# A change to a kernel

A Trainium2 kernel in raw Bass. Each change is traced through the code before it is run; then its result is given, and at the end why.

## The inputs

From the reference program:

~~~python
D_MODEL = 1024
BATCH = 1
SEQ = 512
DEPTH = 2
N_A_LAYERS = DEPTH // 2
N_B_LAYERS = DEPTH - N_A_LAYERS
DEEPNORM_ALPHA = (2 * DEPTH) ** 0.25
DEEPNORM_BETA = (8 * DEPTH) ** -0.25
LN_EPS = 1e-5
RMS_EPS = 1e-6
GDN_HEADS = 8
GDN_DK = 128
GDN_DV = 128
GDN_CONV = 4
GDN_CHUNK = 64
GDN_QK = GDN_HEADS * GDN_DK
GDN_V = GDN_HEADS * GDN_DV
GDN_IN = 2 * GDN_QK + 2 * GDN_V + 2 * GDN_HEADS
MLA_HEADS = 16
MLA_NOPE = 64
MLA_ROPE = 32
MLA_V = 64
MLA_KV_RANK = 256
MLA_Q_RANK = 384
MLA_QBLOCK = 128
ROPE_THETA = 10000.0
PEER_HEADS = 8
PEER_NKEYS = 128
PEER_N = PEER_NKEYS * PEER_NKEYS
PEER_DQ = 256
PEER_DHALF = PEER_DQ // 2
PEER_TOPK = 16
PEER_TOKEN_BLOCK = 512
kernel_name = 'yoco_gdn_mla_peer_deepnorm'
~~~

The reference program's inputs, by name, type and shape:

~~~text
x: float32 [1, 512, 1024]
positions: int32 [1, 512]
a_w_in: float32 [1, 1024, 4112]
a_conv_w: float32 [1, 4, 3072]
a_a_log: float32 [1, 8]
a_dt_bias: float32 [1, 8]
a_norm_g: float32 [1, 128]
a_w_out: float32 [1, 1024, 1024]
kv_w_a: float32 [1024, 288]
kv_norm_g: float32 [256]
kv_w_uk: float32 [256, 1024]
kv_w_uv: float32 [256, 1024]
b_w_qa: float32 [1, 1024, 384]
b_q_norm_g: float32 [1, 384]
b_w_qb: float32 [1, 384, 1536]
b_w_out: float32 [1, 1024, 1024]
peer_w_q: float32 [2, 1024, 2048]
peer_sub_keys: float32 [2, 8, 2, 128, 128]
peer_u: float32 [2, 16384, 1024]
peer_v: float32 [2, 16384, 1024]
ln_g: float32 [2, 2, 1024]
ln_b: float32 [2, 2, 1024]
~~~

## The kernel

This version passes the check below. Parts that the changes do not touch are left out, as marked.

~~~python
import math
from contextlib import ExitStack
import concourse.bass as bass
import concourse.mybir as mybir
F32 = mybir.dt.float32
F32R = mybir.dt.float32r
U32 = mybir.dt.uint32
I32 = mybir.dt.int32
ALU = mybir.AluOpType
ACT = mybir.ActivationFunctionType
AX = mybir.AxisListType
P = 128
SEQ = 512
TT = SEQ // P
D = 1024
KC = D // P
BANK = 512
HALVES = D // BANK
# ... lines 19 to 22 left out
HEADS = 8
NKEYS = 128
TOPK = 16
SETS = 2 * HEADS
NEG = -3.0e38
class Chain:
    def __init__(self, eng, sem, before=0, alone=None):
        self.eng, self.sem, self.before, self.count, self.alone = eng, sem, before, 0, alone
    def link(self, ins):
# ... lines 32 to 34 left out
        if self.alone is not None:
            self.eng.sem_inc(self.alone, 1)
    def end(self, count):
        assert self.count == count, self.count
def starts_at_one(eng, *sems):
    for sem in sems:
        eng.sem_inc(sem, 1)
# ... lines 42 to 52 left out
    def sb(self, name, shape, dt=F32):
        return self.ctx.enter_context(self.nc.sbuf_tensor(f"{self.name}_{name}", shape, dt))
    def ps(self, name, shape, dt=F32):
        return self.ctx.enter_context(self.nc.psum_tensor(f"{self.name}_{name}", shape, dt))
    def sem(self, name):
        self.sems.append(self.nc.alloc_semaphore(name=f"{self.name}_{name}"))
        return self.sems[-1]
    def block(self):
        return self.nc.Block()
def make_constants(nc, c):
    with Stage(nc, "const") as s:
        zeroed, made, itoa, copied = s.sem("zeroed"), s.sem("made"), s.sem("iota"), s.sem("copied")
        iota_i = s.sb("iota_i", [P, P], I32)
        with s.block() as block:
            @block.gpsimd
            def _(pool):
                nc.gpsimd.memset(c["ident"][:], 0.0).then_inc(zeroed, 1)
                nc.gpsimd.memset(c["ones"][:], 1.0).then_inc(zeroed, 1)
                nc.gpsimd.iota(iota_i[:], pattern=[[1, P]], base=0, channel_multiplier=0).then_inc(itoa, 1)
                pool.wait_ge(zeroed, 2)
# ... lines 73 to 90 left out
            def _(dve):
                dve.wait_ge(itoa, 1)
                nc.vector.tensor_copy(c["iota"][:], iota_i[:]).then_inc(copied, 1)
                dve.wait_ge(made, 6)
                dve.wait_ge(copied, 1)
def transpose_tokens(nc, c, h, hT):
    with Stage(nc, f"t{nc.next_id()}") as s:
        flipped, taken = s.sem("flipped"), s.sem("taken")
        bank = [s.ps(f"bank{i}", [P, BANK]) for i in range(2)]
        with s.block() as block:
            @block.tensor
            def _(pe):
                for k in range(KC):
                    if k >= 2:
                        pe.wait_ge(taken, k - 1)
                    for t in range(TT):
                        last = nc.tensor.transpose(bank[k % 2][:, t * P:(t + 1) * P], h[:, t, k * P:(k + 1) * P],
                                                   c["ident"][:])
                    last.then_inc(flipped, 1)
            @block.vector
            def _(dve):
                for k in range(KC):
                    dve.wait_ge(flipped, k + 1)
                    nc.vector.tensor_copy(hT[:, k, :], bank[k % 2][:]).then_inc(taken, 1)
                dve.wait_ge(taken, KC)
def peer_select(nc, c, name, hT, w_q, sub_keys, giT):
    SLABS = SETS * P // BANK
    PER = BANK // P
    with Stage(nc, name) as s:
# ... lines 120 to 123 left out
        masked = s.sb("masked", [P, TT, NKEYS])
# ... lines 125 to 136 left out
        hot = s.sb("hot", [P, HEADS, TOPK * TOPK])
# ... lines 138 to 143 left out
        logits, expd, picked, turned, done = s.sem("logits"), s.sem("expd"), s.sem("picked"), s.sem("turned"), s.sem("done")
        qps = [s.ps(f"qps{i}", [P, SEQ]) for i in range(2)]
        sps = [s.ps(f"sps{i}", [P, TT, NKEYS]) for i in range(2)]
# ... lines 147 to 150 left out
        with s.block() as block:
            @block.sync
            def _(sp):
                sp.dma_start(keys[:], sub_keys.rearrange("h p n d -> n (h p) d")).then_inc(load_k, 16)
                with sp.Fori(0, SLABS // 2) as i:
                    for b in range(2):
                        sp.wait_ge(projected, i * ROUND1 + 1)
                        sp.dma_start(wslab[b][:], wq_v[bass.ds(2 * i + b, 1)]).then_inc(load_w[b], 16)
            @block.tensor
            def _(pe):
# ... lines 161 to 169 left out
                with pe.Fori(0, SLABS // 2) as i:
                    def score(n):
                        pe.wait_ge(qready, i * ROUND1 + n + 1)
                        pe.wait_ge(ranked, i * ROUND1 + n + 1)
                        for t in range(TT):
                            last = nc.tensor.matmul(sps[n % 2][:, t, :], qT[n % 2][:, t * P:(t + 1) * P],
                                                    keysT[:, bass.ds(i * ROUND1 + n, 1), :], start=True, stop=True)
# ... lines 177 to 188 left out
                with pe.Fori(0, TT) as i:
# ... lines 190 to 194 left out
            def _(act):
                for q in range(SETS // 4):
                    act.wait_ge(kflip, q + 1)
                    nc.scalar.copy(keysT[:, 4 * q:4 * q + 4, :], tps[:]).then_inc(ktaken, 1)
                with act.Fori(0, SLABS // 2) as i:
                    for n in range(ROUND1):
                        act.wait_ge(projected, i * ROUND1 + n + 2)
                        if n >= 2:
                            act.wait_ge(scored, i * ROUND1 + n - 1)
                        nc.scalar.copy(qT[n % 2][:], qps[n % 2][:]).then_inc(qready, 1)
                with act.Fori(0, TT) as i:
                    act.wait_ge(logits, i + 1)
                    nc.scalar.activation(picks[:, 0, :], picks[:, 0, :], ACT.Exp).then_inc(expd, 1)
            @block.vector
            def _(dve):
                nc.vector.memset(mass[:], 0.0).then_inc(ranked, 2)
                PER_SET = 5
                with dve.Fori(0, SLABS // 2) as i:
                    ch = Chain(dve, chain, i * (ROUND1 * PER_SET), passed)
                    for n in range(ROUND1):
                        sc, e = sps[n % 2], i * ROUND1 + n
                        dve.wait_ge(scored, e + 1)
                        dve.sem_inc(passed, 1)
# ... lines 218 to 230 left out
                        ch.link(nc.vector.tensor_copy(val[:, bass.ds(e, 1), :, :], best[:].unsqueeze(1)))
                        nc.vector.tensor_copy(num[:, bass.ds(e, 1), :, :], besti[:].unsqueeze(1)).then_inc(ranked, 1)
# ... lines 233 to 235 left out
                with dve.Fori(0, TT) as i:
                    ch = Chain(dve, chain, SETS * PER_SET + i * PER_TILE, passed)
                    nc.vector.tensor_copy(valt[:].unsqueeze(2), val[:, :, bass.ds(i, 1), :])
                    ch.link(nc.vector.tensor_copy(numt[:].unsqueeze(2), num[:, :, bass.ds(i, 1), :]))
# ... lines 240 to 242 left out
                    hot4 = hot[:].rearrange("p h (a b) -> p h a b", a=TOPK)
                    for hh in range(HEADS):
                        last = nc.vector.tensor_tensor(cand4[:, hh],
                                                       v4[:, hh, 0].unsqueeze(2).broadcast_to([P, TOPK, TOPK]),
                                                       v4[:, hh, 1].unsqueeze(1).broadcast_to([P, TOPK, TOPK]), ALU.add)
# ... lines 248 to 253 left out
                        last = nc.vector.match_replace(candm[:, hh, :], top[:, hh, 0:8], cand[:, hh, :], NEG)
                    ch.link(last)
                    for hh in range(HEADS):
                        last = nc.vector.max(top[:, hh, 8:16], candm[:, hh, :])
                    ch.link(last)
                    for hh in range(HEADS):
                        last = nc.vector.max_index(topi[:, hh, 8:16], top[:, hh, 8:16], candm[:, hh, :])
                    ch.link(last)
                    g3 = picks[:, 0, :].rearrange("p (h k) -> p h k", k=TOPK)
                    last = nc.vector.tensor_tensor(g3, top[:], top[:, :, 0:1].broadcast_to([P, HEADS, TOPK]), ALU.subtract)
                    last.then_inc(logits, 1)
                    for side, (op, k) in enumerate(((ALU.logical_shift_right, 4), (ALU.bitwise_and, 15))):
                        ch.link(nc.vector.tensor_scalar(digit[:], topi[:].rearrange("p h k -> p (h k)"), k, None, op))
                        ch.link(nc.vector.tensor_copy(digitf[:], digit[:]))
                        ch.link(nc.vector.tensor_tensor(hot[:].rearrange("p h (k a) -> p (h k) a", a=TOPK),
                                                        digitf[:].unsqueeze(2).broadcast_to([P, HEADS * TOPK, TOPK]),
                                                        c["iota"][:, 0:TOPK].unsqueeze(1).broadcast_to([P, HEADS * TOPK, TOPK]),
                                                        ALU.is_equal))
                        for hh in range(HEADS):
                            last = nc.vector.tensor_tensor(hot4[:, hh], hot4[:, hh],
                                                           n4[:, hh, side].unsqueeze(1).broadcast_to([P, TOPK, TOPK]), ALU.mult)
                        ch.link(last)
                        ch.link(nc.vector.tensor_reduce(picks[:, 1 + side, :], hot[:].rearrange("p h (k a) -> p (h k) a", a=TOPK),
                                                        axis=AX.X, op=ALU.add))
                    dve.wait_ge(expd, i + 1)
                    ch.link(nc.vector.tensor_reduce(mass[:], g3, axis=AX.X, op=ALU.add))
                    ch.link(nc.vector.reciprocal(mass[:], mass[:]))
                    last = nc.vector.tensor_tensor(g3, g3, mass[:].unsqueeze(2).broadcast_to([P, HEADS, TOPK]), ALU.mult)
                    last.then_inc(picked, 1)
                    dve.wait_ge(turned, i + 1)
                    nc.vector.tensor_copy(giT[:, :, bass.ds(i * P, P)], gps[:]).then_inc(done, 1)
# ... lines 285 to 345 stand in the diff
    BLOCKS = NKEYS
    GROUP = 4
    OUTS = TT * HALVES
    with Stage(nc, name) as s:
        hTh, hTl = s.sb("hTh", [P, KC, SEQ], F32R), s.sb("hTl", [P, KC, SEQ], F32R)
        u = [s.sb(f"u{i}", [P, D]) for i in range(GROUP)]
        v = [s.sb(f"v{i}", [P, D]) for i in range(GROUP)]
        vh = [s.sb(f"vh{i}", [P, D], F32R) for i in range(GROUP)]
        vl = [s.sb(f"vl{i}", [P, D], F32R) for i in range(GROUP)]
        g = [s.sb(f"g{i}", [P, SEQ]) for i in range(GROUP)]
        uTh = [s.sb(f"uTh{i}", [P, KC, P], F32R) for i in range(2)]
        uTl = [s.sb(f"uTl{i}", [P, KC, P], F32R) for i in range(2)]
        act_h = [s.sb(f"acth{i}", [P, SEQ], F32R) for i in range(GROUP)]
        act_l = [s.sb(f"actl{i}", [P, SEQ], F32R) for i in range(GROUP)]
        gel = [s.sb(f"gel{i}", [P, SEQ]) for i in range(2)]
        eased = s.sb("eased", [P, 1])
        tps = [s.ps(f"tps{i}", [P, BANK]) for i in range(2)]
        hps = [s.ps(f"hps{i}", [P, SEQ]) for i in range(2)]
        ops = [s.ps(f"ops{i}", [P, BANK]) for i in range(4)]
        load_u = [s.sem(f"load_u{i}") for i in range(GROUP)]
        load_v = [s.sem(f"load_v{i}") for i in range(GROUP)]
        load_g = [s.sem(f"load_g{i}") for i in range(GROUP)]
        flip, u_high, u_low = s.sem("flip"), s.sem("u_high"), s.sem("u_low")
        v_high, v_low = s.sem("v_high"), s.sem("v_low")
        hid, gelued, gated, gated_high, gated_low = (s.sem(n) for n in ("hid", "gelued", "gated", "gated_high", "gated_low"))
        summed, added = s.sem("summed"), s.sem("added")
        h_high, h_low = s.sem("h_high"), s.sem("h_low")
        u_v = u_tab.rearrange("(b p) d -> b p d", p=P)
        v_v = v_tab.rearrange("(b p) d -> b p d", p=P)
        ROUND = 2 * GROUP
        f32 = lambda ap: ap.bitcast(F32)
        rows = lambda ap: ap.rearrange("p k n -> p (k n)")
        with s.block() as block:
            @block.sync
            def _(sp):
                with sp.Fori(0, BLOCKS // ROUND) as i:
                    for b in range(ROUND):
                        at = i * ROUND + b
                        sp.wait_ge(gated, i * ROUND + b - GROUP + 2 if b >= GROUP else i * ROUND + 1)
                        sp.dma_start(u[b % GROUP][:], u_v[bass.ds(at, 1)]).then_inc(load_u[b % GROUP], 16)
                        sp.dma_start(g[b % GROUP][:], gates[:, bass.ds(at, 1), :]).then_inc(load_g[b % GROUP], 16)
                        sp.wait_ge(v_low, i * ROUND + b - GROUP + 2 if b >= GROUP else i * ROUND + 1)
                        sp.dma_start(v[b % GROUP][:], v_v[bass.ds(at, 1)]).then_inc(load_v[b % GROUP], 16)
            @block.tensor
            def _(pe):
                starts_at_one(pe, flip, summed)
                pe.wait_ge(h_low, 1)
                with pe.Fori(0, BLOCKS // ROUND) as i:
                    def flip_block(b):
                        pe.wait_ge(load_u[b % GROUP], 16 * (2 * i + b // GROUP + 1))
                        pe.wait_ge(u_low, 2 * (i * ROUND + b) + 1)
                        for half in range(2):
                            for j in range(4):
                                k = 4 * half + j
                                last = nc.tensor.transpose(tps[half][:, j * P:(j + 1) * P], u[b % GROUP][:, k * P:(k + 1) * P],
                                                           c["ident"][:])
                            last.then_inc(flip, 1)
                    for grp in range(2):
# ... lines 404 to 417 left out
                        for part in range(OUTS // 4):
                            for x in range(GROUP):
# ... lines 420 to 423 left out
                                for o in range(4):
                                    t, half = (4 * part + o) // HALVES, (4 * part + o) % HALVES
                                    if x == 0:
                                        pe.wait_ge(added, i * 2 * OUTS + grp * OUTS + 4 * part + o + OUTS - 3)
                                    for n, (lhsT, rhs) in enumerate(((act_h, vh), (act_h, vl), (act_l, vh))):
                                        last = nc.tensor.matmul(ops[o][:], lhsT[x][:, t * P:(t + 1) * P],
                                                                rhs[x][:, half * BANK:(half + 1) * BANK],
# ... lines 431 to 434 left out
            def _(act):
                nc.scalar.copy(rows(hTh[:]), rows(hT[:])).then_inc(h_high, 1)
                with act.Fori(0, BLOCKS // ROUND) as i:
                    def split_u(b):
                        for half in range(2):
                            act.wait_ge(flip, 2 * (i * ROUND + b) + half + 2)
                            if b >= 2 and half == 0:
                                act.wait_ge(hid, i * ROUND + b - 1)
                            nc.scalar.copy(rows(uTh[b % 2][:, 4 * half:4 * half + 4, :]), tps[half][:]).then_inc(u_high, 1)
                    def gated_part(b):
                        act.wait_ge(gated, i * ROUND + b + 2)
                        nc.scalar.copy(act_h[b % GROUP][:], gel[b % 2][:]).then_inc(gated_high, 1)
                    for grp in range(2):
                        if grp == 0:
                            split_u(0)
                        for x in range(GROUP):
# ... lines 451 to 453 left out
                            nc.scalar.copy(vh[x][:], v[x][:]).then_inc(v_high, 1)
# ... lines 455 to 464 left out
            def _(pool):
                starts_at_one(pool, v_low)
                with pool.Fori(0, BLOCKS // ROUND) as i:
                    for b in range(ROUND):
                        pool.wait_ge(v_high, i * ROUND + b + 1)
                        x = b % GROUP
                        nc.gpsimd.tensor_tensor(vl[x][:], v[x][:], f32(vh[x][:]), ALU.subtract).then_inc(v_low, 1)
            @block.vector
            def _(dve):
# ... lines 474 to 477 left out
                with dve.Fori(0, BLOCKS // ROUND) as i:
                    def split_u(b):
                        for half in range(2):
                            dve.wait_ge(u_high, 2 * (i * ROUND + b) + half + 1)
                            if b >= 2 and half == 0:
                                dve.wait_ge(hid, i * ROUND + b - 1)
                            nc.vector.tensor_tensor(rows(uTl[b % 2][:, 4 * half:4 * half + 4, :]), tps[half][:],
                                                    f32(rows(uTh[b % 2][:, 4 * half:4 * half + 4, :])),
                                                    ALU.subtract).then_inc(u_low, 1)
                    for grp in range(2):
# ... lines 488 to 499 left out
                        for o in range(OUTS):
                            dve.wait_ge(summed, (2 * i + grp) * OUTS + o + 2)
                            dve.wait_ge(added, (2 * i + grp) * OUTS + o + 1)
                            t, half = o // HALVES, o % HALVES
                            nc.vector.tensor_tensor(acc[:, t, half * BANK:(half + 1) * BANK],
                                                    acc[:, t, half * BANK:(half + 1) * BANK], ops[o % 4][:],
# ... lines 506 to 509 left out
def gdn_project(nc, c, name, xT, w_in, conv_w, qkvT, z, logits):
    SLABS = GDN_QKV * P // BANK
    PER = BANK // P
    ROUND = 2 * PER
    with Stage(nc, name) as s:
# ... lines 515 to 526 left out
        with s.block() as block:
            @block.sync
            def _(sp):
                sp.dma_start(taps[0:CONV * GDN_QKV, :], conv_w.rearrange("j (t c) -> (j t) c", c=P)).then_inc(load_taps, 16)
                with nc.allow_non_contiguous_dma(reason="sixteen columns"):
                    sp.dma_start(wtail[:], w_in[:, (SLABS + 2) * BANK:].rearrange("(k p) n -> p k n", p=P)).then_inc(load_taps, 16)
                with sp.Fori(0, SLABS // 2) as i:
                    for b in range(2):
                        sp.wait_ge(projected, i * ROUND + 1)
                        sp.dma_start(wslab[b][:], w_v[bass.ds(2 * i + b, 1)]).then_inc(load_w[b], 16)
                for b in range(2):
                    sp.wait_ge(projected, SLABS * PER + 1)
                    sp.dma_start(wslab[b][:], w_v[SLABS + b]).then_inc(load_z[b], 16)
            @block.tensor
            def _(pe):
# ... lines 542 to 545 left out
                with pe.Fori(0, SLABS // 2) as i:
# ... lines 547 to 573 left out
            def _(dve):
# ... lines 575 to 578 left out
                with dve.Fori(0, SLABS // 2) as i:
                    ch = Chain(dve, mixed, i * (ROUND * (CONV - 1)))
                    for n in range(ROUND):
                        at = i * ROUND + n
                        src, dst = pp[n % 4], conv[n % 2]
                        dve.wait_ge(projected, at + 2)
                        dve.wait_ge(silued, at + 1)
                        def tap(j):
                            return tapsT[:, bass.ds(at + j * GDN_QKV, 1)]
# ... lines 588 to 596 left out
            def _(act):
                act.wait_ge(taps_ready, 1)
                nc.scalar.copy(conv[1][:, 0:1], tapsT[:, 0:1]).then_inc(silued, 2)
                with act.Fori(0, SLABS // 2) as i:
                    for n in range(ROUND):
                        at = i * ROUND + n
                        act.wait_ge(convolved, at + 5)
                        nc.scalar.activation(qkvT[:, bass.ds(at, 1), :], conv[n % 2][:].unsqueeze(1), ACT.Silu).then_inc(silued, 1)
                for n in range(2 * TT):
                    act.wait_ge(zmade, n + 1)
                    nc.scalar.activation(z[:, n % TT, (n // TT) * BANK:(n // TT + 1) * BANK], pp[n % 4][:],
                                         ACT.Silu).then_inc(ztaken, 1)
                act.wait_ge(zmade, 2 * TT + 1)
                nc.scalar.copy(logits[:], pp[0][:, 0:TT * 16].rearrange("p (t n) -> p t n", t=TT)).then_inc(ztaken, 1)
                act.wait_ge(ztaken, 2 * TT + 1)
def gdn_normalize(nc, c, name, qkvT):
    GROUP = 4
    with Stage(nc, name) as s:
# ... lines 615 to 621 left out
        with s.block() as block:
            @block.scalar
            def _(act):
                starts_at_one(act, rooted)
                act.wait_ge(ready, 2)
                for part, mul in ((0, float(P)), (1, 1.0)):
                    with act.Fori(0, rounds // 2) as i:
                        base = (i + part * (rounds // 2)) * GROUP
                        for n in range(GROUP):
                            act.wait_ge(summed, base + 1)
                            nc.scalar.activation(sq[n][:].unsqueeze(1), qkvT[:, bass.ds(base + n, 1), :], ACT.Square).then_inc(squared, 1)
                        for n in range(GROUP):
                            act.wait_ge(summed, base + n + 2)
                            act.wait_ge(scaled, base + 1)
                            nc.scalar.activation(rt[n][:], total[n][:], ACT.Sqrt, bias=eps[part][:], scale=mul).then_inc(rooted, 1)
            @block.tensor
            def _(pe):
                starts_at_one(pe, summed)
                with pe.Fori(0, rounds) as i:
                    for n in range(GROUP):
                        pe.wait_ge(squared, i * GROUP + n + 1)
                        pe.wait_ge(rooted, i * GROUP + 1)
                        nc.tensor.matmul(total[n][:], c["ones"][:], sq[n][:], start=True, stop=True).then_inc(summed, 1)
            @block.vector
            def _(dve):
                starts_at_one(dve, scaled)
                nc.vector.memset(eps[0][:], P * RMS_EPS).then_inc(ready, 1)
                nc.vector.memset(eps[1][:], RMS_EPS).then_inc(ready, 1)
                with dve.Fori(0, rounds) as i:
                    for n in range(GROUP):
                        dve.wait_ge(rooted, i * GROUP + n + 2)
                        nc.vector.reciprocal(rt[n][:], rt[n][:]).then_inc(halved, 1)
                    for n in range(GROUP):
                        dve.wait_ge(halved, i * GROUP + n + 1)
                        at = qkvT[:, bass.ds(i * GROUP + n, 1), :]
                        nc.vector.tensor_tensor(at, at, rt[n][:].unsqueeze(1), ALU.mult).then_inc(scaled, 1)
                dve.wait_ge(scaled, rounds * GROUP + 1)
def gdn_gates(nc, c, name, logits, a_log, dt_bias, gate):
    H = GDN_HEADS
    with Stage(nc, name) as s:
# ... lines 662 to 665 left out
        wide = lambda ap: ap.unsqueeze(1).broadcast_to([P, TT, H])
        flat = lambda ap: ap.rearrange("p t h -> p (t h)")
        with s.block() as block:
            @block.sync
            def _(sp):
                sp.dma_start(arow[:], a_log.broadcast_to([P, H])).then_inc(load, 16)
                sp.dma_start(brow[:], dt_bias.broadcast_to([P, H])).then_inc(load, 16)
# ... lines 673 to 688 left out
                ch.link(nc.vector.tensor_copy(flat(gate["last"][:]), sums[:, 1, :]))
# ... lines 690 to 693 left out
            def _(act):
                act.wait_ge(load, 32)
                nc.scalar.activation(arow[:], arow[:], ACT.Exp).then_inc(acted, 1)
                nc.scalar.activation(gate["beta"][:], logits[:, :, 0:H], ACT.Exp, scale=-1.0).then_inc(acted, 1)
                act.wait_ge(chain, 3)
                nc.scalar.activation(e[:], t[:], ACT.Exp).then_inc(acted, 1)
                act.wait_ge(acted, 3)
                nc.scalar.activation(e[:], e[:], ACT.Ln, bias=c["ones"][:, 0:1]).then_inc(acted, 1)
                act.wait_ge(chain, 12)
                nc.scalar.activation(gate["exp"][:], gate["sum"][:], ACT.Exp).then_inc(acted, 1)
                nc.scalar.activation(gate["last"][:], gate["last"][:], ACT.Exp).then_inc(acted, 1)
                nc.scalar.activation(gate["rest"][:], gate["rest"][:], ACT.Exp).then_inc(acted, 1)
            @block.tensor
            def _(pe):
                pe.wait_ge(chain, 9)
                nc.tensor.matmul(sums[:, 0, :], c["upper"][:], flat(gate["g"][:]), start=True, stop=True)
                nc.tensor.matmul(sums[:, 1, :], c["ones"][:], flat(gate["g"][:]), start=True, stop=True).then_inc(summed, 1)
# ... lines 711 to 718 left out
def gdn_recur(nc, c, name, qkvT, gate, o):
    G = 2
    H, C = GDN_HEADS, TT
# ... lines 722 to 726 left out
    with Stage(nc, name) as s:
# ... lines 728 to 735 left out
        bank = [[s.ps(f"bank{j}_{k}", [P, C, P]) for k in range(8 // G)] for j in range(G)]
        pe_done, act_done, dve_done = s.sem("pe_done"), s.sem("act_done"), s.sem("dve_done")
        ident4 = c["ident"][:].unsqueeze(1).broadcast_to([P, C, P])
        block4 = c["block16"][:].unsqueeze(1).broadcast_to([P, C, P])
        lower4 = c["lower"][:].unsqueeze(1).broadcast_to([P, C, P])
        strict4 = c["strict"][:].unsqueeze(1).broadcast_to([P, C, P])
        def ps(step, j):
            return bank[j][PE_STEPS.names.index(step) % len(bank[j])]
        with s.block() as block:
            @block.tensor
            def _(pe):
                starts_at_one(pe, pe_done)
                with pe.Fori(0, H // G) as i:
# ... lines 749 to 776 left out
                    each("qk", of("kS"), lambda j, n: qkvT[:, bass.ds(i * G + j, 1), n * P:(n + 1) * P],
# ... lines 778 to 818 left out
            def _(act):
                starts_at_one(act, act_done)
                with act.Fori(0, H // G) as i:
# ... lines 822 to 830 left out
                    def copy(step):
                        do(step, lambda j: nc.scalar.copy(b[step][j][:], ps(step, j)[:]), pes=[step])
                    act.wait_ge(pe_done, PE_STEPS.rounds(i))
                    act.wait_ge(dve_done, DVE_STEPS.rounds(i))
                    do("gB", lambda j: nc.scalar.copy(b["gB"][j][:], gate["g"][:, :, bass.ds(i * G + j, 1)].broadcast_to([P, C, P])))
                    for part, step in ((1, "kS"), (2, "vS")):
                        do(step, lambda j: nc.scalar.copy(b[step][j][:].rearrange("p n t -> p (n t)").unsqueeze(1),
                                                          qkvT[:, bass.ds(i * G + j + part * H, 1), :]))
                    do("dec", lambda j: nc.scalar.activation(b["gap"][j][:], b["gap"][j][:], ACT.Exp, scale=-1.0), dves=["gap"])
                    do("expRow", lambda j: nc.scalar.activation(b["expRow"][j][:], ps("row", j)[:], ACT.Exp), pes=["row"])
                    do("decMT", lambda j: nc.scalar.copy(b["decMT"][j][:], ps("decT", j)[:]), pes=["decT"])
                    do("U", lambda j: nc.scalar.copy(b["U"][j][:], ps("LT", j)[:]), pes=["LT"])
                    copy("L2")
                    do("L4", lambda j: nc.scalar.copy(b["L4"][j][:], ps("L4", j)[:]), pes=["L4"])
                    copy("L8")
                    copy("YT")
                    copy("N")
                    copy("N2")
                    copy("N4T")
                    do("wT", lambda j: nc.scalar.mul(b["wT"][j][:], ps("wT", j)[:], -1.0), pes=["wT"])
                    for n in range(C):
                        do(f"v{n}", lambda j: nc.scalar.copy(b["vnew"][j][:, n, :], ps(f"v{n}", j)[:, 0, :]), pes=[f"v{n}"])
                        do(f"o{n}", lambda j: nc.scalar.copy(o[:, n, bass.ds((i * G + j) * P, P)], ps(f"o{n}", j)[:, 0, :]), pes=[f"o{n}"])
                act.wait_ge(act_done, ACT_STEPS.rounds(H // G))
            @block.vector
            def _(dve):
                starts_at_one(dve, dve_done)
                with dve.Fori(0, H // G) as i:
# ... lines 859 to 867 left out
                    def col(m, j):
                        return gate[m][:, :, bass.ds(i * G + j, 1)].broadcast_to([P, C, P])
                    tt = nc.vector.tensor_tensor
                    def gaps(j):
                        for n in range(C):
                            last = nc.vector.tensor_scalar(b["gap"][j][:, n, :], ps("row", j)[:, n, :],
                                                           gate["sum"][:, n, bass.ds(i * G + j, 1)], 0.0, ALU.subtract, ALU.max)
                        return last
                    def lows(j):
                        for n in range(C):
                            last = nc.vector.scalar_tensor_tensor(b["L"][j][:, n, :], ps("kk", j)[:, n, :],
                                                                  gate["beta"][:, n, bass.ds(i * G + j, 1)],
# ... lines 880 to 883 left out
                    do("qg", lambda j: tt(b["qg"][j][:].rearrange("p n t -> p (n t)").unsqueeze(1),
                                          qkvT[:, bass.ds(i * G + j, 1), :],
                                          b["expRow"][j][:].rearrange("p n t -> p (n t)").unsqueeze(1), ALU.mult), acts=["expRow"])
# ... lines 887 to 907 left out
                    for n in range(1, C):
                        do(f"s{n}", lambda j: nc.vector.scalar_tensor_tensor(
                            state[j][:], state[j][:], gate["last"][:, n, bass.ds(i * G + j, 1)], ps(f"s{n}", j)[:, 0, :],
                            ALU.mult, ALU.add), pes=[f"s{n}", f"o{n}"], dves=[f"s{n - 1}"])
                dve.wait_ge(dve_done, DVE_STEPS.rounds(H // G))
def gdn_gate_out(nc, c, name, o, z, norm_g):
    H, L = GDN_HEADS, TT * GDN_HEADS
    with Stage(nc, name) as s:
# ... lines 916 to 922 left out
        with s.block() as block:
            @block.sync
            def _(sp):
                sp.dma_start(grow[:], norm_g.broadcast_to([P, P])).then_inc(load, 16)
            @block.vector
            def _(dve):
                ch = Chain(dve, chain)
                ch.link(nc.vector.memset(eps[:], RMS_EPS))
                ch.link(nc.vector.tensor_tensor(sq[:], o3, o3, ALU.mult))
                ch.link(nc.vector.tensor_reduce(ss[:], sq[:], axis=AX.X, op=ALU.add))
                dve.wait_ge(rooted, 1)
                ch.link(nc.vector.reciprocal(ss[:], ss[:]))
                ch.link(nc.vector.tensor_tensor(o3, o3, ss[:].unsqueeze(2).broadcast_to([P, L, P]), ALU.mult))
                dve.wait_ge(load, 16)
                ch.link(nc.vector.tensor_tensor(o3, o3, grow[:].unsqueeze(1).broadcast_to([P, L, P]), ALU.mult))
                ch.link(nc.vector.tensor_tensor(o3, o3, z3, ALU.mult))
            @block.scalar
            def _(act):
                act.wait_ge(chain, 3)
                nc.scalar.activation(ss[:], ss[:], ACT.Sqrt, bias=eps[:], scale=1.0 / P).then_inc(rooted, 1)
def project_out(nc, c, name, oT, w_out, h):
    with Stage(nc, name) as s:
        w = s.sb("w", [P, KC, D])
        bank = [s.ps(f"bank{i}", [P, BANK]) for i in range(4)]
        load, made, added = s.sem("load"), s.sem("made"), s.sem("added")
        with s.block() as block:
            @block.sync
            def _(sp):
                sp.dma_start(w[:], w_out.rearrange("(k p) n -> p k n", p=P)).then_inc(load, 16)
            @block.tensor
            def _(pe):
                pe.wait_ge(load, 16)
                for n in range(TT * HALVES):
                    t, half = n // HALVES, n % HALVES
                    if n >= 4:
                        pe.wait_ge(added, n - 3)
                    for k in range(KC):
                        last = nc.tensor.matmul(bank[n % 4][:], oT[:, k, t * P:(t + 1) * P], w[:, k, half * BANK:(half + 1) * BANK],
                                                start=(k == 0), stop=(k == KC - 1))
                    last.then_inc(made, 1)
            @block.vector
            def _(dve):
                for n in range(TT * HALVES):
                    t, half = n // HALVES, n % HALVES
                    dve.wait_ge(made, n + 1)
                    piece = h[:, t, half * BANK:(half + 1) * BANK]
                    nc.vector.scalar_tensor_tensor(piece, piece, ALPHA, bank[n % 4][:], ALU.mult, ALU.add).then_inc(added, 1)
                dve.wait_ge(added, TT * HALVES)
def normalize(nc, c, name, h, ln_g, ln_b):
    with Stage(nc, name) as s:
# ... lines 973 to 977 left out
        with s.block() as block:
            @block.sync
            def _(sp):
                sp.dma_start(grow[:], ln_g.broadcast_to([P, D])).then_inc(load, 16)
                sp.dma_start(brow[:], ln_b.broadcast_to([P, D])).then_inc(load, 16)
            @block.vector
            def _(dve):
                ch = Chain(dve, chain)
                for t in range(TT):
                    for half in range(2):
                        last = nc.vector.bn_stats(stats[:, t, half, :], h[:, t, half * BANK:(half + 1) * BANK])
# ... lines 989 to 999 left out
                wide = lambda ap: ap.unsqueeze(1).broadcast_to([P, TT, D])
# ... lines 1001 to 1003 left out
            def _(act):
                act.wait_ge(chain, 2)
                nc.scalar.activation(std[:], mv[:, :, 1], ACT.Sqrt, bias=eps[:]).then_inc(rooted, 1)
# ... lines 1007 to 1029 left out
                def _(sp):
                    sp.dma_start(debug.rearrange("(t p) d -> p t d", p=P), h[:]).then_inc(st, 16)
                    sp.wait_ge(st, 16)
# ... lines 1033 to 1040 left out
    for _ in range(n - 1):
# ... lines 1042 to 1045 left out
def rope_tables(nc, c, name, positions, cos, sin):
    MAGIC = 1.5 * 2.0 ** 23
    EDGE = 3.1415925
    with Stage(nc, name) as s:
# ... lines 1050 to 1053 left out
        with s.block() as block:
            @block.sync
            def _(sp):
                with nc.allow_non_contiguous_dma(reason="one position per partition"):
                    sp.dma_start(posi[:], positions.rearrange("a (t p) -> p (a t)", p=P)).then_inc(load, 16)
            @block.vector
            def _(dve):
# ... lines 1061 to 1065 left out
                ch.link(nc.vector.tensor_tensor(ang[:], pos[:].unsqueeze(2).broadcast_to([P, TT, HALF]),
                                                freq[:].unsqueeze(1).broadcast_to([P, TT, HALF]), ALU.mult))
# ... lines 1068 to 1078 left out
            def _(act):
                act.wait_ge(chain, 2 + 8)
                nc.scalar.activation(sin[:], sin[:], ACT.Sin).then_inc(acted, 1)
                act.wait_ge(chain, 2 + 16)
                nc.scalar.activation(cos[:], cos[:], ACT.Sin).then_inc(acted, 1)
                act.wait_ge(acted, 2)
def mla_project(nc, c, name, hT, w_kv_a, kv_norm_g, w_uk, w_uv, w_qa, q_norm_g, w_qb, cos, sin, q, k, v):
    KV = KV_RANK + ROPE
    with Stage(nc, name) as s:
# ... lines 1088 to 1097 left out
        bank = [s.ps(f"bank{i}", [P, BANK]) for i in range(4)]
# ... lines 1099 to 1102 left out
        with s.block() as block:
            @block.sync
            def _(sp):
                sp.dma_start(wkv[:], rows(w_kv_a)).then_inc(load[0], 16)
                sp.dma_start(wqa[:], rows(w_qa)).then_inc(load[1], 16)
                sp.dma_start(gkv[:], kv_norm_g.unsqueeze(0).broadcast_to([P, KV_RANK])).then_inc(load[2], 16)
                sp.dma_start(gq[:], q_norm_g.broadcast_to([P, Q_RANK])).then_inc(load[2], 16)
                sp.dma_start(wuk[:], rows(w_uk)).then_inc(load[3], 16)
                sp.dma_start(wuv[:], rows(w_uv)).then_inc(load[3], 16)
                sp.dma_start(wqb[:], rows(w_qb)).then_inc(load[3], 16)
# ... lines 1113 to 1115 left out
            def _(pe):
                n = 0
                def slot():
                    if n >= 4:
                        pe.wait_ge(taken, n - 3)
                    return bank[n % 4]
# ... lines 1122 to 1151 left out
            def _(act):
                n = 0
                for dst, width in ((kv, KV), (qa, Q_RANK)):
                    for t in range(TT):
                        act.wait_ge(made, n + 1)
                        nc.scalar.copy(dst[:, t, :], bank[n % 4][:, 0:width]).then_inc(taken, 1)
                        n += 1
                for done in (3, 8):
                    act.wait_ge(chain, done)
                    width = KV_RANK if done == 3 else Q_RANK
                    nc.scalar.activation(sr[:], ss[:], ACT.Sqrt, bias=eps[:], scale=1.0 / width).then_inc(rooted, 1)
                for dstT in (kvT, qaT):
                    for kc in range(dstT.shape[1]):
                        act.wait_ge(made, n + 1)
                        nc.scalar.copy(dstT[:, kc, :], bank[n % 4][:]).then_inc(taken, 1)
                        n += 1
                for t in range(TT):
                    for what, b in up:
                        act.wait_ge(made, n + 1)
                        if what == "k":
                            dst = k[:, t, 8 * b:8 * b + 8, 0:NOPE]
                            src = bank[n % 4][:].rearrange("p (h d) -> p h d", d=NOPE)
                        else:
                            flat = v[:, t, :] if what == "v" else q[:, t].rearrange("p h d -> p (h d)")
                            dst, src = flat[:, b * BANK:(b + 1) * BANK], bank[n % 4][:]
                        nc.scalar.copy(dst, src).then_inc(taken, 1)
                        n += 1
            @block.vector
            def _(dve):
# ... lines 1181 to 1183 left out
                for at, (m, width, g, ready) in enumerate(((kv, KV_RANK, gkv, kvready), (qa, Q_RANK, gq, qaready))):
                    x = m[:, :, 0:width]
                    dve.wait_ge(taken, TT * (at + 1))
                    ch.link(nc.vector.tensor_tensor(sq[:, :, 0:width], x, x, ALU.mult))
                    ch.link(nc.vector.tensor_reduce(ss[:], sq[:, :, 0:width], axis=AX.X, op=ALU.add))
                    dve.wait_ge(rooted, at + 1)
                    ch.link(nc.vector.reciprocal(sr[:], sr[:]))
                    ch.link(nc.vector.tensor_tensor(x, x, sr[:].unsqueeze(2).broadcast_to([P, TT, width]), ALU.mult))
                    dve.wait_ge(load[2], 32)
                    last = nc.vector.tensor_tensor(x, x, g[:].unsqueeze(1).broadcast_to([P, TT, width]), ALU.mult)
                    last.then_inc(ready, 1)
                    if at == 0:
                        ch.link(nc.vector.memset(ss[:, 0:1], 0.0))
                def rotate(out, x, heads):
                    cs = cos[:].unsqueeze(2).broadcast_to([P, TT, heads, HALF])
# ... lines 1199 to 1211 left out
def mla_attend(nc, c, name, q, k, v, o):
# ... lines 1213 to 1217 left out
    with Stage(nc, name) as s:
# ... lines 1219 to 1227 left out
        def score(i, j):
            m, at = spot[i]
            return m[j][:, at:at + (i + 1) * P]
        with s.block() as block:
# ... lines 1232 to 1272 left out
            def _(act):
                starts_at_one(act, act_done)
                with act.Fori(0, MLA_HEADS // G) as r:
                    def pe_at(step, j):
                        act.wait_ge(pe_done, PE_STEPS.after(r, step, j))
                    for dst, src in ((qs, q), (ks, k)):
                        for j in range(G):
                            act.wait_ge(pe_done, PE_STEPS.rounds(r))
                            nc.scalar.copy(dst[j][:].unsqueeze(2), src[:, :, bass.ds(r * G + j, 1), :]).then_inc(act_done, 1)
                    for j in range(G):
                        pe_at("qT", j)
                        nc.scalar.copy(qT[j][0:QK, :], E[j][0:QK, :]).then_inc(act_done, 1)
# ... lines 1285 to 1290 left out
                    for j in range(G):
                        pe_at("p3", j)
                        nc.scalar.copy(probT[j][3][:].rearrange("p k q -> p (k q)"), A[j][:]).then_inc(act_done, 1)
            @block.vector
            def _(dve):
                nc.vector.tensor_scalar(far[:], c["lower"][:], -1.0, 1.0e30, ALU.add, ALU.mult).then_inc(masked, 1)
                starts_at_one(dve, dve_done)
                with dve.Fori(0, MLA_HEADS // G) as r:
# ... lines 1299 to 1320 left out
                    for j in range(G):
                        pe_at("o", j)
                        dve.wait_ge(dve_done, DVE_STEPS.after(r, "rr", j))
                        nc.vector.tensor_tensor(o[:, :, bass.ds((r * G + j) * VDIM, VDIM)],
                                                Cb[j][:, 256:].rearrange("p (t d) -> p t d", d=VDIM),
                                                rs[j][:].unsqueeze(2).broadcast_to([P, TT, VDIM]), ALU.mult).then_inc(dve_done, 1)
# ... lines 1327 to 1341 left out
def peer_layer(nc, c, name, h, hT, w_q, sub_keys, u_tab, v_tab, gates):
    with Stage(nc, f"{name}k") as s:
        giT = s.sb("giT", [P, 3, SEQ])
# ... lines 1345 to 1350 left out
            def _(dve):
                nc.vector.tensor_scalar(h[:], h[:], ALPHA, None, ALU.mult).then_inc(scaled, 1)
                dve.wait_ge(scaled, 1)
    peer_experts(nc, c, f"{name}e", hT, h, u_tab, v_tab, gates)
def yoco_trunk(nc, x, positions, a_w_in, a_conv_w, a_a_log, a_dt_bias, a_norm_g, a_w_out, kv_w_a, kv_norm_g, kv_w_uk,
# ... lines 1356 to 1358 left out
    with Stage(nc, "trunk") as s:
        c = {n: s.sb(n, [P, P]) for n in ("ident", "ones", "upper", "lower", "strict", "block16", "iota")}
        h = s.sb("h", [P, TT, D])
        load, stored = s.sem("load"), s.sem("stored")
# ... lines 1363 to 1365 left out
            def _(sp):
                sp.dma_start(h[:], tokens(x)).then_inc(load, 16)
                sp.wait_ge(load, 16)
# ... lines 1369 to 1383 left out
        with s.block() as block:
            @block.sync
            def _(sp):
                sp.dma_start(tokens(out), h[:]).then_inc(stored, 16)
                sp.wait_ge(stored, 16)
# ... lines 1389 to 1406 left out
~~~

## The check

Each version is built for the chip and then run in the instruction-level simulator with its race detector on. The run must end, and the outputs must be finite and agree with the reference within bounds. A version can fail by a data race, a semaphore race, a deadlock, NaN or inf, wrong values, a read of memory that it has not written, or a refusal by the build. The simulator fills memory that was never written with NaN and refuses most reads of bytes that still belong to an earlier tile.

## Change 1, to the kernel above

~~~diff
--- before.py
+++ after.py
@@ -285,61 +285,72 @@
                     dve.wait_ge(done, i + 1)
                     ch.end(PER_TILE)
 def peer_gates(nc, c, name, giT, gates):
-    RING = 8
-    ROUNDS = P // RING
+    BATCH = 8
+    QUAD = 4
+    BATCHES = P // BATCH
+    SLOTS = 4
     with Stage(nc, name) as s:
-        first = [s.sb(f"first{i}", [P, NKEYS]) for i in range(RING)]
-        second = [s.sb(f"second{i}", [P, NKEYS]) for i in range(RING)]
+        first = [s.sb(f"first{i}", [P, BATCH, NKEYS]) for i in range(SLOTS)]
+        second = [s.sb(f"second{i}", [P, BATCH, NKEYS]) for i in range(SLOTS)]
         grid = [s.sb(f"grid{i}", [P, NKEYS, P]) for i in range(2)]
-        raised = s.sb("raised", [P, 1])
-        bank = [s.ps(f"bank{i}", [P, 4, P]) for i in range(4)]
-        zero, zeroed = s.sb("zero", [P, 1]), s.sem("zeroed")
-        hot, spread, filled, stored = s.sem("hot"), s.sem("spread"), s.sem("filled"), s.sem("stored")
-        with s.block() as block:
-            @block.vector
-            def _(dve):
-                with dve.Fori(0, TT * ROUNDS) as i:
-                    for r in range(RING):
-                        if r % 4 == 0:
-                            dve.wait_ge(spread, 2 * i + 1)
-                        at = i * RING + r
-                        nc.vector.tensor_scalar(first[r][:], c["iota"][:], giT[:, 1, bass.ds(at, 1)],
-                                                giT[:, 0, bass.ds(at, 1)], ALU.is_equal, ALU.mult)
-                        last = nc.vector.tensor_scalar(second[r][:], c["iota"][:], giT[:, 2, bass.ds(at, 1)],
-                                                       None, ALU.is_equal)
-                        if r % 4 == 3:
-                            last.then_inc(hot, 1)
+        raised, zero = s.sb("raised", [P, 1]), s.sb("zero", [P, 1])
+        bank = [s.ps(f"bank{i}", [P, QUAD, P]) for i in range(2 * SLOTS)]
+        first_hot, second_hot, spread, filled, stored = (s.sem(n) for n in ("first_hot", "second_hot", "spread", "filled", "stored"))
+        zeroed = s.sem("zeroed")
+        ROUNDS = TT * BATCHES // SLOTS
+        QUADS = 2 * SLOTS
+        with s.block() as block:
+            @block.vector
+            def _(dve):
+                with dve.Fori(0, ROUNDS) as i:
+                    for r in range(SLOTS):
+                        dve.wait_ge(spread, i * QUADS + 2 * r + 1)
+                        for m in range(BATCH):
+                            at = (i * SLOTS + r) * BATCH + m
+                            last = nc.vector.tensor_scalar(first[r][:, m, :], c["iota"][:], giT[:, 1, bass.ds(at, 1)],
+                                                           giT[:, 0, bass.ds(at, 1)], ALU.is_equal, ALU.mult)
+                        last.then_inc(first_hot, 1)
+            @block.gpsimd
+            def _(pool):
+                nc.gpsimd.memset(zero[:], 0.0).then_inc(zeroed, 1)
+                with pool.Fori(0, ROUNDS) as i:
+                    for r in range(SLOTS):
+                        pool.wait_ge(spread, i * QUADS + 2 * r + 1)
+                        at = (i * SLOTS + r) * BATCH
+                        nc.gpsimd.tensor_tensor(second[r][:], c["iota"][:].unsqueeze(1).broadcast_to([P, BATCH, NKEYS]),
+                                                giT[:, 2, bass.ds(at, BATCH)].unsqueeze(2).broadcast_to([P, BATCH, NKEYS]),
+                                                ALU.is_equal).then_inc(second_hot, 1)
             @block.tensor
             def _(pe):
-                starts_at_one(pe, spread)
-                with pe.Fori(0, TT * ROUNDS // 2) as i:
-                    for q in range(4):
-                        pe.wait_ge(hot, 4 * i + q + 1)
-                        pe.wait_ge(filled, 4 * i + q + 1)
-                        for j in range(4):
-                            r = (4 * q + j) % RING
-                            last = nc.tensor.matmul(bank[q][:, j, :], second[r][:], first[r][:], start=True, stop=True)
-                        last.then_inc(spread, 1)
+                pe.sem_inc(spread, QUADS)
+                with pe.Fori(0, ROUNDS) as i:
+                    for r in range(SLOTS):
+                        pe.wait_ge(first_hot, i * SLOTS + r + 1)
+                        pe.wait_ge(second_hot, i * SLOTS + r + 1)
+                        for half in range(2):
+                            pe.wait_ge(filled, i * QUADS + 2 * r + half + 1)
+                            for m in range(QUAD):
+                                tok = half * QUAD + m
+                                last = nc.tensor.matmul(bank[2 * r + half][:, m, :], second[r][:, tok, :], first[r][:, tok, :],
+                                                        start=True, stop=True)
+                            last.then_inc(spread, 1)
             @block.scalar
             def _(act):
                 act.wait_ge(zeroed, 1)
-                nc.scalar.copy(raised[:, 0:1], zero[:, 0:1]).then_inc(filled, 4)
+                nc.scalar.copy(raised[:], zero[:]).then_inc(filled, QUADS)
                 with act.Fori(0, TT // 2) as pair:
                     for half in range(2):
                         act.wait_ge(stored, 32 * pair + 16)
-                        with act.Fori(0, ROUNDS // 2) as i:
-                            for q in range(4):
-                                act.wait_ge(spread, (2 * pair + half) * (2 * ROUNDS) + 4 * i + q + 2)
-                                nc.scalar.copy(grid[half][:, :, bass.ds(16 * i + 4 * q, 4)],
+                        with act.Fori(0, BATCHES // SLOTS) as i:
+                            for q in range(QUADS):
+                                act.wait_ge(spread, (2 * pair + half) * (2 * BATCHES) + i * QUADS + q + QUADS + 1)
+                                nc.scalar.copy(grid[half][:, :, bass.ds(QUAD * (i * QUADS + q), QUAD)],
                                                bank[q][:].rearrange("p t n -> p n t")).then_inc(filled, 1)
-            @block.gpsimd
-            def _(pool):
-                nc.gpsimd.memset(zero[:], 0.0).then_inc(zeroed, 1)
             @block.sync
             def _(sp):
                 sp.sem_inc(stored, 16)
                 for t in range(TT):
-                    sp.wait_ge(filled, 4 + (t + 1) * P // 4)
+                    sp.wait_ge(filled, QUADS + (t + 1) * 2 * BATCHES)
                     sp.dma_start(gates[:, :, t * P:(t + 1) * P], grid[t % 2][:]).then_inc(stored, 16)
                 sp.wait_ge(stored, 16 * (TT + 1))
 def peer_experts(nc, c, name, hT, acc, u_tab, v_tab, gates):
~~~

### Trace

1. The diff, hunk by hunk.
- Constants: `RING` and the old `ROUNDS` go; `BATCH = 8`, `QUAD = 4`, `BATCHES = 16`, `SLOTS = 4`, `QUADS = 8`, and `ROUNDS = TT * BATCHES // SLOTS` = 16 arrive.
- Buffers: `first` and `second` become four tiles of [128, 8, 128] each; `grid` is unchanged; `bank` grows from 4 to 8 PSUM tiles.
- Semaphores: `hot` splits into `first_hot` and `second_hot`.
- Vector: only `first` is made, eight tokens per slot, behind one `spread` wait.
- GpSimd: the `zero` memset moves here, followed by one `tensor_tensor` per slot into `second`.
- Tensor: `spread` is seeded with 8; each slot gives two quads of four matmuls.
- Scalar: `filled` is seeded with 8, and the drain indices change.
- Sync: the `filled` threshold changes.

2. Space. `first` takes 4 * 8 * 128 * 4 = 16,384 bytes per partition and `second` the same; `grid` takes 131,072. The printed neighbours are `h` 16,384, seven constants 3,584, `giT` 6,144 and `hT` 8 * 512 * 4 = 16,384. The sum is 206,336 bytes, plus two small columns, against about 212,992 usable by the Trainium skill's SBUF page. That leaves roughly 6.5 KiB. Some trunk lines are left out, so the printed lines give a fit and no more. In PSUM, eight tiles of 4 * 128 * 4 = 2,048 bytes are exactly the eight banks; the enclosing `peer_layer` stage prints only the SBUF tile `giT`.

3. Operands. The GpSimd instruction reads `c["iota"]` as [P, 8, 128] with a zero middle step, and `giT[:, 2, at:at+8]` broadcast along the last axis; both are float32 in SBUF, as is the output, with no PSUM operand. Each output element [m, n] compares iota n with token `at + m`, which is the old one-hot. The last `at` is (15 * 4 + 3) * 8 = 504, so tokens 504 to 511 are read, inside 512. The Vector instruction writes `first[r][:, m, :]`, a contiguous run of 128, with the same two pointer scalars as before.

4. Are the values still right? Quad `2r + half` of round i covers tokens 32i + 8r + 4*half onward. Scalar writes grid column `4 * (i * 8 + q)` with i from 0 to 3 inside a tile: q = 0 gives 0, the last gives 4 * 31 = 124. Quad q = 2r + half matches token 8r + 4*half. The matmul keeps `second` as stationary and `first` as moving operand, as before, so the mapping holds.

5. Do Tensor and Scalar hand banks over correctly? `filled` starts at 8. In round 0 Tensor waits for 1 to 8, all satisfied. In round 1, quad 0 waits for 9, meaning one drain, that of bank 0. In round 15, quad 7 waits for 128, which is 8 + 120 drains, covering bank 7 of round 14. Scalar waits for `spread` of 0 + 0 + 0 + 8 + 1 = 9 before its first copy, and 96 + 24 + 7 + 9 = 136 before its last; Tensor finishes at 8 + 128 = 136. Every bank read follows its quad. This pair closes.

6. Grid and store. Sync waits for 8 + 32 = 40 at t = 0, which is 32 drains after the seed, and 136 at t = 3. Scalar's `stored` waits are 16, 16, 48, 48. With the seed of 16, 48 needs the stores of tiles 0 and 1 both complete, so `grid` reuse is safe. The seed copy of `zero` waits for `zeroed`, so it reads written bytes.

7. Are the hot tiles ready before Tensor reads them? Tensor waits for `first_hot` and `second_hot` at 4i + r + 1. GpSimd's increment hangs on the single instruction that writes all of `second[r]`. Vector's increment hangs on the eighth instruction; the skill's PSUM page calls the Vector queue strict FIFO and says engine-attached updates fire on completion, and the old code also put one increment behind several writes. The reader side is ordered after the writers.

8. The reverse direction: may Vector and GpSimd overwrite a slot only after both its quads are consumed? Both use `wait_ge(spread, i * QUADS + 2 * r + 1)`. The seed is 8. Round 0, slot 0 is finished by Tensor after quads 0 and 1, when `spread` is 10. Reusing slot 0 in round 1 waits for 8 + 0 + 1 = 9, reached after quad 0 alone. Slot 3 in round 1 waits for 15, while quad 7 of round 0 brings 16. In round 7, slot 2, the wait is 56 + 4 + 1 = 61, while that slot's second quad in round 6 brings 8 + 48 + 6 = 62. In round 15, slot 3, it is 127 against 128. Every reuse is one quad short.

9. Does the missing quad touch the overwritten bytes? The second quad has `tok` = 4 to 7 and reads `second[r][:, 4:8, :]` and `first[r][:, 4:8, :]`. Vector, after the wait, writes m = 0 to 7, and GpSimd's one instruction writes all eight token rows. Both overlap.

10. Could something else order them? The second quad of slot 0 in round 0 waits for `filled` of 2 and hot counts of 1; none of that holds Vector or GpSimd back. Neither writer waits on any other semaphore in the loop, and later `spread` waits come after the write. The previous code compared 2i + 1 against a seed of 1, which required both quads of the ring, so that spare condition is gone. Producers may often be slower in time, but no wait expresses that, and GpSimd and Vector can run several slots ahead or behind independently.

11. Deadlock check: round 0 producer waits of 1, 3, 5, 7 are met by the seed, and the later ones need less progress than Tensor can make, so no cycle arises. `spread` is incremented by Tensor alone, its seed ahead of the matmuls, and `filled` by Scalar's copies alone, so here a threshold on either has one meaning.

12. Weighing. Space, bank turnover, grid turnover and indices hold. The fault is the write-after-read on tokens 4 to 7 of `first[r]` and `second[r]`, present from round 1 on and left unordered on every schedule. The race detector should report it first; wrong values would only follow on an unlucky schedule. The forecast is a data race.

Verdict before the run: it fails with a data race (chance of passing: 5 in 100).

### Result

The version was refused by the build.

~~~text
AssertionError: tensor_tensor on nc.gpsimd: is_equal with in0 dt.float32, in1 dt.float32 and out dt.float32 has no Pool-engine datapath: with a floating-point out the Pool engine runs only pow, or add, subtract and mult on floating-point inputs (neuron-cc: NCC_IBIR766 "the Pool engine only supports pow/add/subtract/mult for float TensorTensor", or NCC_IXCG966 / NCC_IXCG083 when in0 is a 32- or 64-bit integer); use nc.vector.tensor_tensor
  line 1385, in yoco_trunk: peer_layer(nc, c, "p0", h, hT, peer_w_q[0], peer_sub_keys[0], peer_u[0], peer_v[0], gates)
  line 1357, in peer_layer: peer_gates(nc, c, f"{name}g", giT, gates)
  line 313, in peer_gates: @block.gpsimd
  line 320, in _: nc.gpsimd.tensor_tensor(second[r][:], c["iota"][:].unsqueeze(1).broadcast_to([P, BATCH, NKEYS]),
~~~

## Trying a fix

The message refuses `nc.gpsimd.tensor_tensor` with `is_equal`, float32 inputs and a float32 output: with such an output Pool runs only pow, or add, subtract and mult. The change set this off by moving the `second[r]` comparison to `@block.gpsimd`; the trace's step 3 checked its shapes but not its operator. The comparison needs an engine that has it. Vector, which the message names, made the old `second` and can keep the eight-token instruction, the slots and `second_hot`; Pool keeps the `zero` memset.

The refusal hides the fault of steps 8 to 10. With the seed 8, `spread` reaches i * 8 + 2r + 2 only after both quads of slot r from round i - 1, so the reuse wait must end in + 2. Vector's is the only such wait left once the Pool loop goes.

~~~diff
--- before.py
+++ after.py
@@ -305,5 +305,5 @@
                 with dve.Fori(0, ROUNDS) as i:
                     for r in range(SLOTS):
-                        dve.wait_ge(spread, i * QUADS + 2 * r + 1)
+                        dve.wait_ge(spread, i * QUADS + 2 * r + 2)
                         for m in range(BATCH):
                             at = (i * SLOTS + r) * BATCH + m
@@ -311,14 +311,11 @@
                                                            giT[:, 0, bass.ds(at, 1)], ALU.is_equal, ALU.mult)
                         last.then_inc(first_hot, 1)
+                        at = (i * SLOTS + r) * BATCH
+                        nc.vector.tensor_tensor(second[r][:], c["iota"][:].unsqueeze(1).broadcast_to([P, BATCH, NKEYS]),
+                                                giT[:, 2, bass.ds(at, BATCH)].unsqueeze(2).broadcast_to([P, BATCH, NKEYS]),
+                                                ALU.is_equal).then_inc(second_hot, 1)
             @block.gpsimd
             def _(pool):
                 nc.gpsimd.memset(zero[:], 0.0).then_inc(zeroed, 1)
-                with pool.Fori(0, ROUNDS) as i:
-                    for r in range(SLOTS):
-                        pool.wait_ge(spread, i * QUADS + 2 * r + 1)
-                        at = (i * SLOTS + r) * BATCH
-                        nc.gpsimd.tensor_tensor(second[r][:], c["iota"][:].unsqueeze(1).broadcast_to([P, BATCH, NKEYS]),
-                                                giT[:, 2, bass.ds(at, BATCH)].unsqueeze(2).broadcast_to([P, BATCH, NKEYS]),
-                                                ALU.is_equal).then_inc(second_hot, 1)
             @block.tensor
             def _(pe):
~~~

`peer_select` already runs a broadcast float `is_equal` on Vector, so the instruction should build. Round 0 waits for 2, 4, 6 and 8, all met by the seed of 8. Slot 0 of round 1 waits for 10, after both its quads; slot 3 of round 15 waits for 128, which round 14 supplies. No tile is added, and the build had passed this stage's allocations before it stopped. The remaining risk is a fault elsewhere that the refusal hid. Chance of passing: 91 in 100.

The patched version passed the check.

The run confirms that Vector takes the float `is_equal` and that the patched version passes as a whole; it was not run on a chip. The patch cures the refusal. The change of `spread` to + 2 was not run alone, so it is not proven. Given up is Pool's share of the one-hots; Pool could instead subtract and leave Vector the comparison with zero. In "already runs a broadcast float `is_equal`", the dtype of `digitf` rests on a left-out line.

## Why change 1 failed

The deciding rule comes from the build's message: Pool's float `tensor_tensor` has arithmetic operators and no comparison. The builder asserts while tracing `peer_gates`, so no wait or loop count is ever exercised. Before the change both one-hots were made by `nc.vector.tensor_scalar`, and Pool had only the `zero` memset there, so no comparison met this limit.

On a chip. The build refuses this version, so no program exists and nothing reaches a chip.

The trace in hindsight. Step 3 left out the deciding check. It noted that "both are float32 in SBUF, as is the output, with no PSUM operand", and checked shapes and values. It took memory and dtype as enough and never asked whether Pool runs `ALU.is_equal` on floats. The printed code gave the engine, the operator and the dtypes; the only other printed Pool `tensor_tensor`, in `peer_experts`, uses `ALU.subtract`. That shows a permitted case but does not state the rule, which had to be known.

Step 12 then ranked a race first, although a refusal by the build comes before any simulation.

The arithmetic of step 8 holds on recount. That second fault was never run, and the patched version does not have it by the count of its waits. Step 1's "moves here" is loose: the `zero` memset was already on GpSimd, and only its block moved in the file.

To carry over. When an elementwise operation moves to `nc.gpsimd.tensor_tensor`, check its operator together with input and output dtypes, as well as where the operands live. With a floating-point output, the message allows only `pow`, or `add`, `subtract` and `mult` on floating-point inputs, so a float `is_equal` is refused.
